# A change to a kernel

A Trainium2 kernel in raw Bass. Each change is traced through the code before it is run; then its result is given, and at the end why.

## The inputs

From the reference program:

~~~python
D_MODEL = 2048
BATCH = 1
SEQ = 512
DEPTH = 2
DEC_BATCH = 8
DEC_SEQ = 1
PAST_LEN = 4096
PAGE_SIZE = 128
HEAD_DIM = 128
H_HG = 4
H_ML = 6
H_RT = 6
W_HG = H_HG * HEAD_DIM
W_ML = H_ML * HEAD_DIM
W_RT = H_RT * HEAD_DIM
D_MIX = W_HG + W_ML + W_RT
CONV_W = 4
HG_CHUNK = 16
CHUNK = 64
ROPE_BASE = 10000.0
EPS = 1e-6
COL_SIZES = (W_HG, W_HG, W_HG,
             W_ML, W_ML, W_ML, H_ML, H_ML,
             W_RT, W_RT, W_RT,
             D_MIX)
N_IN = sum(COL_SIZES)
kernel_name = 'hymba_hgrn2_mlstm_retnet_step'
_drawn_inputs = setup_inputs
def setup_inputs(seed: int = 0) -> dict:
    key = jax.random.key(seed)
    ks = jax.random.split(key, 24)
    def nrm(k, shape, s):
        return s * jax.random.normal(k, shape, dtype=jnp.float32)
    return {
        'x_prompt': nrm(ks[0], (BATCH, SEQ, D_MODEL), 1.0),
        'x_sample': nrm(ks[1], (DEC_BATCH, DEC_SEQ, D_MODEL), 1.0),
        'state_hgrn': nrm(ks[2], (DEPTH, DEC_BATCH, H_HG, HEAD_DIM, HEAD_DIM), 0.5),
        'state_mlstm_C': nrm(ks[3], (DEPTH, DEC_BATCH, H_ML, HEAD_DIM, HEAD_DIM), 0.5),
        'state_mlstm_n': nrm(ks[4], (DEPTH, DEC_BATCH, H_ML, HEAD_DIM), 0.5),
        'state_mlstm_m': nrm(ks[5], (DEPTH, DEC_BATCH, H_ML), 1.0),
        'state_mlstm_conv': nrm(ks[6], (DEPTH, DEC_BATCH, CONV_W - 1, 2 * W_ML), 1.0),
        'state_ret': nrm(ks[7], (DEPTH, DEC_BATCH, H_RT, HEAD_DIM, HEAD_DIM), 0.5),
        'c_prompt': nrm(ks[8], (BATCH, D_MODEL), 1.0),
        'c_sample': nrm(ks[9], (DEC_BATCH, D_MODEL), 1.0),
        'g_norm': 1.0 + nrm(ks[10], (DEPTH, D_MODEL), 0.02),
        'w_ada': nrm(ks[11], (DEPTH, D_MODEL, 3 * D_MODEL), 0.5 * D_MODEL ** -0.5),
        'b_ada': nrm(ks[12], (DEPTH, 3 * D_MODEL), 0.02),
        'w_in': nrm(ks[13], (DEPTH, D_MODEL, N_IN), D_MODEL ** -0.5),
        'hgrn_lb': nrm(ks[14], (DEPTH, W_HG), 1.0),
        'mlstm_conv_w': nrm(ks[15], (DEPTH, CONV_W, 2 * W_ML), CONV_W ** -0.5),
        'mlstm_conv_b': nrm(ks[16], (DEPTH, 2 * W_ML), 0.02),
        'mlstm_b_i': nrm(ks[17], (DEPTH, H_ML), 0.1),
        'mlstm_b_f': jnp.linspace(3.0, 6.0, H_ML, dtype=jnp.float32)[None, :] + nrm(ks[18], (DEPTH, H_ML), 0.1),
        'mlstm_skip': 1.0 + nrm(ks[19], (DEPTH, W_ML), 0.02),
        'w_gn': 1.0 + nrm(ks[20], (DEPTH, D_MIX), 0.02),
        'w_out': nrm(ks[21], (DEPTH, D_MIX, D_MODEL), D_MIX ** -0.5),
        'g_final': 1.0 + nrm(ks[22], (D_MODEL,), 0.02),
    }
def setup_inputs(seed=0):
    import zlib
    import numpy as np
    out = dict(_drawn_inputs(seed))
    spreads = {}
    factors = {'mlstm_skip': 8.0, 'w_gn': 8.0, 'g_final': 2.826}
    for name, (base, spread) in spreads.items():
        noise = np.random.default_rng([zlib.crc32(name.encode()), seed]).standard_normal(out[name].shape)
        drawn = base * np.exp(spread * noise) if base else spread * noise
        out[name] = __import__('jax').numpy.asarray(drawn.astype(out[name].dtype))
    for name, factor in factors.items():
        out[name] = (out[name] * factor).astype(out[name].dtype)
    return out
~~~

## The kernel

This version passes the check below. Parts that the changes do not touch are left out, as marked.

~~~python
from contextlib import ExitStack
import numpy as np
import concourse.bass as bass
from concourse import mybir
F32 = mybir.dt.float32
F32R = mybir.dt.float32r
U8 = mybir.dt.uint8
ALU = mybir.AluOpType
ACT = mybir.ActivationFunctionType
P = 128
DEPTH, D, T, NS, HD = 2, 2048, 512, 8, 128
KB = D // P
TOK = T + NS
# ... lines 14 to 18 left out
NH = H_HG + H_ML + H_RT
# ... lines 20 to 31 left out
ADA_N = 512
ADA_GROUPS = 2 * D // ADA_N
ADA_K = 2
ADA_PIECES = KB // ADA_K
ADA_SLOTS = 5
ADA_PAIRS = ADA_GROUPS * ADA_PIECES // 2
ADA_LATE = 2
# ... lines 39 to 43 left out
TILES = 4 * NH + KB
R_GN, R_SKIP, R_CW = 0, NH, NH + H_ML
R_CB = R_CW + CONV_W * 2 * H_ML
R_NORM = R_CB + 2 * H_ML
R_LB = R_NORM + KB
N_PRM = R_LB + DEPTH * H_HG
# ... lines 50 to 53 left out
C_PAIR = C_ONE + 128
# ... lines 55 to 57 left out
GR = 98
# ... lines 59 to 101 left out
def program(nc, x_prompt, x_sample, st_hg, st_c, st_n, st_m, st_conv, st_rt, c_prompt, c_sample, g_norm,
# ... lines 103 to 105 left out
    with ExitStack() as ctx:
# ... lines 107 to 111 left out
        mx = ctx.enter_context(nc.psum_tensor("mx", [P, 4, 512], F32))
# ... lines 113 to 132 left out
        qd, dt = sb("qd", P, T), sb("dt", P, T)
# ... lines 134 to 168 left out
        mod = sb("mod", P, 3 * KB, 9)
        ag = sb("ag", P, KB, 9)
# ... lines 171 to 182 left out
        y_kept = nc.dram_tensor("y_kept", [DEPTH, P, KB * TOK], F32, kind="Internal").ap()
        rows_kept = nc.dram_tensor("rows_kept", [DEPTH, 2 * H_ML, T], F32, kind="Internal").ap()
# ... lines 185 to 188 left out
        pair = cst[0:GR, C_PAIR:C_PAIR + 2]
# ... lines 190 to 201 left out
        hi_done, lo_done = sem("hi_done"), sem("lo_done")
# ... lines 203 to 213 left out
        prm_tr, prm_taken = sem("prm_tr"), sem("prm_taken")
        ada_taken, ada_sum = sem("ada_taken"), sem("ada_sum")
# ... lines 216 to 223 left out
        vs = {n: sem("v_" + n) for n in ("qk", "a", "chain", "ss", "ho", "blk", "lev", "pred",
                                         "conv_q", "conv_k", "ls", "lsz", "r", "qd", "osc", "nrow", "kw", "d1", "var")}
# ... lines 226 to 265 left out
            at = (levf if s < 3 else xv)[:, first:first + 2 * ADA_N]
            return at.rearrange("p (k n) -> p k n", k=ADA_K)
        def ada_quarter(pair):
            return 3 + pair * 53 // 29 if pair < ADA_PAIRS - ADA_LATE else 4 * KB - 6
        def loads_of(piece):
            return piece_slot[:piece].count(piece_slot[piece])
        def session_of(h, x):
            return 3 * (h - FIRST_ML) + x
        def head_of(l, h):
            kind = KINDS[h]
            i = KINDS[:h].count(kind)
            return kind, i, i + l * COUNT[kind], l * NH + h, l * TILES + 4 * h
        def same_parity(g):
            l, h = divmod(g, NH)
            return sum(KINDS[x % NH] == KINDS[h] and x % 2 == g % 2 for x in range(g + 1))
        def o_ready(e, l, kb):
            if kb < LOW_FIRST:
                e.wait_ge(o_lo_first, l * LOW_FIRST + kb + 1)
            else:
                e.wait_ge(o_lo, l * (KB - LOW_FIRST) + kb - LOW_FIRST + 1)
        def high_of(t):
            return whi_third if t % TILES == 2 else whi[:, t % 2, :]
        def ht(g, j):
            return g * 4 + j + 3
        block = ctx.enter_context(nc.Block())
        @block.sync
        def _(e):
            def load(t, par, src):
                e.wait_ge(lo_done, t - 1)
                for b in range(2):
                    e.dma_start(raw[:, 2 * par + b, :].rearrange("p (k n) -> p k n", k=KB // 2),
                                src[:, b * KB // 2:(b + 1) * KB // 2, :]).then_inc(raw_in[par], 16)
            def params(l):
                for r0, r1, src in (
                        (R_GN, R_SKIP, w_gn[l].rearrange("(r d) -> r d", d=HD)),
                        (R_SKIP, R_CW, skip[l].rearrange("(r d) -> r d", d=HD)),
                        (R_CW, R_CB, conv_w[l].rearrange("j (r d) -> (j r) d", d=HD)),
                        (R_CB, R_NORM, conv_b[l].rearrange("(r d) -> r d", d=HD)),
                        (R_NORM, R_LB, g_norm[l].rearrange("(r d) -> r d", d=HD)),
                        (R_LB, N_PRM, hgrn_lb.rearrange("l (r d) -> (l r) d", d=HD))):
# ... lines 306 to 313 stand in the diff
                                    w_in[l].rearrange("(k p) n -> p k n", p=P)[:, b * KB // 2:(b + 1) * KB // 2, col:col + HD]
                                    ).then_inc(raw_in[j], 16)
            def first_piece(p):
                at = piece_at[piece_slot[p]]
                earlier = [x for x in range(p) if piece_slot[x] == piece_slot[p]]
                if earlier:
                    e.wait_ge(piece_used, earlier[-1] + 1)
                elif piece_slot[p] in (6, 7, 8, 9):
                    e.wait_ge(xt_ready, KB)
                wa = w_ada[0].rearrange("(k p) n -> p k n", p=P)
                if p < KB:
                    src, dst = wa[:, p, 0:D], at
                else:
                    b, k = divmod(p - KB, KB // 2)
                    src = wa[:, 2 * k:2 * k + 2, D + b * D // 2:D + (b + 1) * D // 2]
                    dst = at.rearrange("p (k n) -> p k n", k=2)
                e.dma_start(dst, src).then_inc(piece_in[piece_slot[p]], 16)
            e.dma_start(cst[:], cst_d).then_inc(const_in, 16)
            e.dma_start(crow[0:1, :], c_prompt).then_inc(c_in, 16)
            e.dma_start(crow[1:9, :], c_sample).then_inc(c_in, 16)
            e.dma_start(srow, x_sample.rearrange("b t d -> (b t) d")).then_inc(x_in, 16)
            e.dma_start(xrow, x_prompt[0].rearrange("(b p) d -> p b d", p=P)).then_inc(x_in, 16)
            for p in range(FIRST_PIECES):
                first_piece(p)
                if p == 5:
                    params(0)
                if p == 11:
                    e.dma_start(levf[:, 0:LEVELS * 128], lm_d).then_inc(lm_in, 16)
                if p == 17:
                    e.wait_ge(piece_used, 2)
                    first_tiles(0)
            for l in range(DEPTH):
                wi = w_in[l].rearrange("(k p) n -> p k n", p=P)
                wo = w_out[l].rearrange("(k p) n -> p k n", p=P)
                if l:
                    e.wait_ge(gsem["v2"], l)
                e.dma_start(gw[:], wi[:, :, COL_GATES:COL_GATES + 2 * H_ML]).then_inc(gates_in, 16)
                e.dma_start(gb[0:H_ML, 0:1], b_i[l].rearrange("(h a) -> h a", a=1)).then_inc(gates_in, 16)
                e.dma_start(gb[H_ML:2 * H_ML, 0:1], b_f[l].rearrange("(h a) -> h a", a=1)).then_inc(gates_in, 16)
                e.dma_start(m6[:], st_m[l].rearrange("b h -> h b"), allow_slow_non_contiguous=True).then_inc(gates_in, 16)
# ... lines 354 to 400 left out
                else:
                    e.wait_ge(ada_used, ADA_GROUPS * ADA_PIECES)
# ... lines 403 to 454 left out
                t = l * TILES + 4 * NH
                e.wait_ge(y_saved, (l + 1) * 16)
                def y_load(n):
                    if n < 2:
                        e.wait_ge(vs["qk"], (l + 1) * NH)
                    elif n < 6:
                        e.wait_ge(head_done, (l + 1) * NH + 1)
                    else:
                        e.wait_ge(out_added, l * KB + n - 3)
                    e.dma_start(y_tile(n), y_kept[l, :, n * TOK:(n + 1) * TOK]).then_inc(y_first[n] if n < 2 else y_in[n % 4], 16)
                def ada_load(piece):
                    if piece == 4:
                        e.wait_ge(out_added, l * KB + 2)
                    if piece >= ADA_SLOTS:
                        e.wait_ge(ada_used, piece - ADA_SLOTS + 1)
                    n, s = divmod(piece, ADA_PIECES)
                    e.dma_start(ada_slot(piece), w_ada[1].rearrange("(k p) n -> p k n", p=P)
                                [:, ADA_K * s:ADA_K * (s + 1), n * ADA_N:(n + 1) * ADA_N]).then_inc(adb_in[piece % ADA_SLOTS], 16)
                def ada_loads(first, quarters):
                    if l:
                        return first
                    upto = min(2 * sum(ada_quarter(p) < quarters for p in range(ADA_PAIRS)) + ADA_SLOTS, 2 * ADA_PAIRS)
                    for piece in range(first, upto):
                        ada_load(piece)
                    return max(first, upto)
                y_load(0)
                y_load(1)
                load(t + 2, 0, wo[:, :, 2 * P:3 * P])
                store(NH - 1)
                for n in range(2, 6):
                    y_load(n)
                if l == 0:
                    for piece in range(4):
                        ada_load(piece)
                loaded = 4
                load(t + 3, 1, wo[:, :, 3 * P:4 * P])
                if l == 0:
                    ada_load(4)
                    loaded = 5
                for n in range(2, KB):
                    if 6 <= n + 3 < KB:
                        y_load(n + 3)
                    loaded = ada_loads(loaded, 4 * n - 5)
                    if n + 2 < KB:
# ... lines 499 to 507 stand in the diff
                fin_freed(e, last - 1)
                fin_freed(e, last)
                if b == 4:
                    e.dma_start(y_s.rearrange("b t d -> (b t) d"), ysrow).then_inc(out_st, 16)
                else:
                    e.dma_start(y_p[0, b * P:(b + 1) * P, :], yrow[:, b, :]).then_inc(out_st, 16)
            e.wait_ge(out_st, 80)
            e.wait_ge(stored, 16 * (stores_before(DEPTH * NH) - 1))
        @block.gpsimd
        def _(e):
            def low(t, par):
                e.wait_ge(hi_done, t + 1)
                if t % TILES == 2:
                    e.wait_ge(tile_done, t - 1)
                w = raw[:, 2 * par:2 * par + 2, :].rearrange("p a b -> p (a b)")
                for c in range(LOW_CUT):
                    cs = slice(c * KB * P // LOW_CUT, (c + 1) * KB * P // LOW_CUT)
                    last = e.tensor_tensor(wlo[:, par, cs], w[:, cs], high_of(t)[:, cs].bitcast(F32), ALU.subtract)
                last.then_inc(lo_done, 1)
            def low_o(l, kb):
                e.wait_ge(o_hi, l * KB + kb + 1)
                e.tensor_tensor(hl[:, kb, :], o[:, kb, :], hh[:, kb, :].bitcast(F32), ALU.subtract).then_inc(o_lo, 1)
            for l in range(DEPTH):
                for j in range(2):
                    low(l * TILES + j, j)
                for i in range(0, NH):
                    for j in range(2, 6 if i + 1 < NH else 5):
                        low(i * 4 + (l * TILES + j), j % 2)
                for kb in range(LOW_FIRST, 12):
                    low_o(l, kb)
                low(l * TILES + 4 * NH + 1, 1)
                for kb in range(12, KB):
                    low_o(l, kb)
                for n in range(2, KB):
                    low(l * TILES + 4 * NH + n, n % 2)
        @block.tensor
        def _(e):
            def quarter(par, part, ready=None, parts=4):
                for kb in range(KB // parts * part, KB // parts * (part + 1)):
# ... lines 547 to 576 left out
            def norm(n):
                if n:
                    e.wait_ge(prm_taken, 4)
                for m, src in enumerate((zw, z)):
                    e.wait_ge(sq_acc, 2 * n + m + 1)
                    for b in range(2):
                        last = e.matmul(mx[:, 2 + b if n == 0 else 3 * b, 0:HALF], ones, src[:, b * HALF:(b + 1) * HALF],
                                        start=(m == 0), stop=(m == 1))
                last.then_inc(sq_sum, 1)
            for l in range(DEPTH):
                t0 = l * TILES
# ... lines 588 to 635 left out
                def ada_columns(n, at, bank, before):
                    e.wait_ge(ada_taken, before + n + 1)
                    for c in range(4):
                        last = e.matmul(mx[:, bank, (4 * n + c) * 9:(4 * n + c) * 9 + 9],
                                        at[n % 2][:, c * P:(c + 1) * P], ssum, start=True, stop=True)
                    last.then_inc(ada_sum, 1)
                def ada_pair(pair):
                    n = pair // 4
                    if pair == 0:
                        e.wait_ge(gate_ready, 1)
                    if n >= 2 and pair % 4 == 0:
                        e.wait_ge(ada_taken, n - 1)
                    for piece in (2 * pair, 2 * pair + 1):
                        e.wait_ge(adb_in[piece % ADA_SLOTS], 16 * (piece // ADA_SLOTS + 1))
                        for j in range(ADA_K):
                            kb = ADA_K * (piece % ADA_PIECES) + j
                            r = 32 * (kb % 4)
                            last = e.matmul(mx[r:r + 32, n % 2, :], sct[:, kb, :], ada_slot(piece)[:, j, :],
                                            start=(kb < 4), stop=(kb >= KB - 4))
                        last.then_inc(ada_used, 1)
                    if n and pair % 4 == 1:
                        ada_columns(n - 1, (qd, dt), 2, 0)
                if l == 0:
                    for p in range(27):
# ... lines 660 to 662 left out
                        if p == 12:
                            norm(0)
# ... lines 665 to 668 left out
                def tile_wait(t, j, g):
                    e.wait_ge(lo_done, t + 1)
                    e.wait_ge(taken, g * 4 + (j + 1))
                def tile(t, j, g, hooks):
                    tile_wait(t + j, j, g)
                    for part in range(8):
                        last = quarter(j % 2, part, parts=8)
                        if part == 7:
                            last.then_inc(tile_done, 1)
                        elif part % 2 and j == 3 and g % NH == NH - 1:
                            last.then_inc(z_quarter, 1)
                        for hook in hooks.get(part, ()):
                            hook()
                def third(t, g):
                    e.wait_ge(hi_done, t + 1)
                    for m, (w, x) in enumerate(((whi_third, hh), (whi_third, hl), (wlo[:, 0, :], hh))):
                        if m == 2:
                            e.wait_ge(lo_done, t + 1)
# ... lines 687 to 715 left out
                    e.wait_ge(gsem["both"], l + 1)
# ... lines 717 to 732 left out
                def hooks_of(h):
# ... lines 734 to 765 left out
                        def scores():
# ... lines 767 to 769 left out
                            if kind == "ml":
                                e.wait_ge(as_["cvo"], n + 1)
                                e.wait_ge(as_["dt"], n + 1)
                                e.wait_ge(vs["qd"], n + 1)
# ... lines 774 to 777 left out
                        def level_scores(vs_range):
                            def run():
                                for lv in vs_range:
# ... lines 781 to 788 left out
                                    for c in range(NC):
                                        for b in range(1 if lv + 1 == LEVELS else 2):
# ... lines 791 to 793 left out
                                            query = x1[:, PAD + t0_:PAD + t0_ + 64] if lv < 0 else qd[:, t0_:t0_ + 64]
# ... lines 795 to 812 left out
                        def outputs():
                            e.wait_ge(vs["ss"], g + 1)
                            w = HD + 1 if kind == "ml" else HD
                            for c in range(NC):
                                out = mx[:, c, 0:w]
                                last = e.matmul(out, a[:, c, :], vt[:, c, 0:w], start=True, stop=(c == 0))
                                if c:
                                    last = e.matmul(out, qd[:, c * CH:(c + 1) * CH], st[:, c - 1, 0:w], start=False, stop=True)
# ... lines 821 to 857 left out
                for h in range(NH):
# ... lines 859 to 867 left out
                    if h >= FIRST_ML:
                        for j, part, x in ((0, 7, 0), (1, 3, 1), (1, 7, 2)):
                            own[j][part] = own[j].get(part, ()) + (lambda x=x: gate_session(h, x),)
# ... lines 871 to 876 left out
                def out_part(n, part):
                    if part == 0:
                        e.wait_ge(lo_done, t0 + 4 * NH + n + 1)
                        if n >= 2:
                            e.wait_ge(out_added, l * KB + n - 1)
                        else:
                            e.wait_ge(taken, (l + 1) * NH * 4 + n + 1)
                    last = quarter(n % 2, part, (lambda kb: o_ready(e, l, kb)) if n == 0 else None)
                    if part == 3:
                        last.then_inc(tile_done, 1)
                for n in range(2):
                    for part in range(3):
                        out_part(n, part)
                        if (n, part) == (1, 0):
                            late[5][0]()
                            for c in range(4):
                                last = tr(mx[:, 0, c * P:(c + 1) * P], gate_sum[:, c, :], P)
                            last.then_inc(gate_tr, 1)
                def out_pass(m):
                    if m == 0:
                        e.wait_ge(hi_done, t0 + 4 * NH + 3)
                        e.wait_ge(out_added, l * KB + 1)
                    if m == 2:
                        e.wait_ge(lo_done, t0 + 4 * NH + 3)
                    w, x = ((whi, hh), (whi, hl), (wlo, hh))[m]
                    for kb in range(KB):
                        for b in range(2):
                            last = e.matmul(pj[:, b, 0:HALF], w[:, 0, kb * P:(kb + 1) * P], x[:, kb, b * HALF:(b + 1) * HALF],
                                            start=(kb == 0 and m == 0), stop=(kb == KB - 1 and m == 2))
                    if m == 2:
                        last.then_inc(tile_done, 1)
                for n in range(KB):
                    for part in range(0 if n > 1 else 3, 3 if n == 2 else 4):
                        if n == 2:
                            out_pass(part)
                        else:
                            out_part(n, part)
                        if l == 0 and (n, part) == (10, 3):
                            e.wait_ge(gate_ready, 1)
                            params_next()
                        if l == 0:
                            for pair in range(ADA_PAIRS):
# ... lines 919 to 928 stand in the diff
                if i >= 7:
                    fin_freed(e, i - 7)
                n = NS if b == 4 else P
                for c in range(4):
                    src = o[:, 4 * m + c, T:TOK] if b == 4 else o[:, 4 * m + c, b * P:(b + 1) * P]
                    last = tr(fin_bank(i)[0:n, c * P:(c + 1) * P], src, P)
                last.then_inc(fin_t, 1)
            for i in range(3):
                if i == 2:
                    e.wait_ge(out_added, DEPTH * KB - 1)
                turned(i)
            e.wait_ge(fin_acc, 1)
            for b in range(4):
                e.matmul(mx[:, 3, b:b + 1], zw[:, b * P:(b + 1) * P], ones[:, 0:1], start=True, stop=True)
            e.matmul(mx[0:NS, 3, 4:5], zw[:, T:TOK], ones[:, 0:1], start=True, stop=True).then_inc(fin_sum, 1)
            e.wait_ge(out_added, DEPTH * KB)
            for i in range(3, len(FIN)):
                turned(i)
        @block.scalar
        def _(e):
            def act(out, in_, func, **kw):
                return e.activation(out, in_, func, **kw)
            e.preload_act_table_set("natural_log_exp_and_others")
            e.drain().then_inc(taken, 2)
            e.wait_ge(sct_ready, 1)
            c_cols, c_log = t1[:, 0:9 * KB], t2[:, 0:9 * KB]
            act(c_cols, mx[:, 2, 0:9 * KB], ACT.Copy)
            act(c_log, mx[:, 2, 0:9 * KB], ACT.Abs)
            e.drain()
            act(c_log, c_log, ACT.Exp, scale=-1.0)
            e.drain()
            act(c_log, c_log, ACT.Ln, bias=1.0).then_inc(silu_log, 1)
            e.wait_ge(silu_sig, 1)
            act(c_log, c_log, ACT.Exp).then_inc(silu_exp, 1)
            e.wait_ge(sct_ready, 2)
            act(o[:, :, T:TOK], mx[:, 3, 0:NS * KB].rearrange("p (k s) -> p k s", s=NS), ACT.Copy).then_inc(sct_taken, 1)
            for kb in range(KB):
                e.wait_ge(xt_ready, kb + 1)
                act(o[:, kb, 0:T], pj[:, kb % 4, :], ACT.Copy).then_inc(xt_taken, 1)
            def high(t, half, par, used=True):
                e.wait_ge(raw_in[par], half * 32)
                if used:
                    e.wait_ge(tile_done, t - 1)
                act(high_of(t), raw[:, 2 * par:2 * par + 2, :].rearrange("p a b -> p (a b)"), ACT.Copy).then_inc(hi_done, 1)
            def high_o(l, kb):
                act(hh[:, kb, :], o[:, kb, :], ACT.Copy).then_inc(o_hi, 1)
            def norm(n):
                e.wait_ge(sq_sum, n + 1)
                for b in range(2):
                    act(t3[:, b * HALF:(b + 1) * HALF], mx[:, 2 + b if n == 0 else 3 * b, 0:HALF], ACT.Ln, scale=1.0 / D, bias=eps)
                e.drain()
                act(t3[:], t3[:], ACT.Exp, scale=-0.5).then_inc(rs_made, 1)
            def params(bank):
                act(prm[:], mx[:, bank, 0:N_PRM], ACT.Copy).then_inc(prm_taken, 1)
                act(bia[:], mx[:, bank, 128:128 + N_BIAS], ACT.Copy).then_inc(prm_taken, 1)
            def block_take(b):
                e.wait_ge(piece_used, KB + b * KB // 2)
                if b == 0:
                    act(zw[:, 0:T], mx[:, 0, :], ACT.Copy).then_inc(block_taken, 1)
                else:
                    act(z[:, 2 * (b - 1) * P:2 * b * P], mx[:, 2 - b, 0:2 * P], ACT.Copy).then_inc(block_taken, 1)
            def ada_take(n, at, banks, before):
                e.wait_ge(ada_used, (before + n + 1) * ADA_PIECES)
                if n >= 2:
                    e.wait_ge(ada_sum, before + n - 1)
                act(at[n % 2][:, 0:512], banks[:, n % 2, :], ACT.Copy).then_inc(ada_taken, 1)
            for l in range(DEPTH):
                if l == 0:
                    e.wait_ge(prm_tr, 1)
                    params(1)
                    norm(0)
                    block_take(0)
                    for j in range(2):
                        high(j, 1, j, False)
                    block_take(1)
# ... lines 1004 to 1011 stand in the diff
                    if l == 0 and kb == 7:
                        block_take(2)
                    if kb == KB - 1:
                        high(l * TILES + 2, l * TILES // 2 + 2, 0, False)
                if l:
                    e.wait_ge(lb_diff, 1)
                    act(lbc[:, 2, :], lbc[:, 2, :], ACT.Exp, scale=-1.0)
                    e.drain()
                    act(lbc[:, 2, :], lbc[:, 2, :], ACT.Ln, bias=1.0).then_inc(lb_ln, 1)
                    e.wait_ge(lb_log, 1)
                    act(lbv[:], lbc[:, 0:2, :], ACT.Exp).then_inc(lb_exp, 1)
                def gate_logs():
                    e.wait_ge(gsem["proj"], l + 1)
                    e.wait_ge(y_saved, (l + 1) * 16)
                    for j in range(4):
                        last = act(g_both[:, j * QUART:(j + 1) * QUART], mx[32 * j:32 * j + 2 * H_ML, 0, 0:QUART], ACT.Identity,
                                   bias=gb[0:2 * H_ML, 0:1])
                    last.then_inc(gsem["both"], 1)
                    e.wait_ge(gsem["rows"], l + 1)
                    act(g_f.rearrange("p (b t) -> p b t", b=2), mx[0:H_ML, 1:3, 0:HALF], ACT.Copy)
                    e.drain()
                    act(g_log, g_f, ACT.Abs)
                    e.drain()
                    act(g_log, g_log, ACT.Exp, scale=-1.0)
                    e.drain()
                    act(g_log, g_log, ACT.Ln, bias=1.0).then_inc(gsem["a1"], 1)
                def gate_exps():
                    e.wait_ge(gsem["v1"], l + 1)
                    act(iw6, iw6, ACT.Exp)
                    act(g_src[:, 0:T], g_src[:, 0:T], ACT.Exp)
                    act(g_floor[:, 0:T], g_floor[:, 0:T], ACT.Exp, scale=-1.0)
                    act(g4[:, 2, :], g4[:, 2, :], ACT.Exp)
                    act(g8[:, 0:2, :], g8[:, 4:6, :], ACT.Exp)
                    act(g8[:, 2, :], g8[:, 3, :], ACT.Exp, scale=-1.0).then_inc(gsem["a2"], 1)
                def head(h):
                        kind, i, n, g, t0 = head_of(l, h)
                        hc = hc2[:, g % 2]
                        def take(j, dst, off, scale=1.0, swapped=None):
                            t = t0 + j
                            src = (mx[:, 0], mx[:, 1]) if (h, j) == (0, 2) else (pj[:, 2 * (j % 2)], pj[:, 2 * (j % 2) + 1])
# ... lines 1052 to 1062 left out
                            elif j == 0:
# ... lines 1064 to 1107 left out
                        elif kind == "ml":
# ... lines 1109 to 1161 left out
                for n in range(2, KB + 2):
                    if n < KB:
                        t = l * TILES + 4 * NH + n
                        high(t, t // 2 + 1, n % 2)
                    if l == 0:
# ... lines 1167 to 1169 left out
                        for j in range(ADA_GROUPS - 1):
                            if (ada_quarter(4 * j + 3) + 6) // 4 == n - 1:
                                ada_take(j, (qd, dt), mx, 0)
# ... lines 1173 to 1184 left out
        def _(e):
            def tt(out, a_, b_, op):
                return e.tensor_tensor(out, a_, b_, op)
            def ts(out, a_, s1, s2, op0, op1=None):
                return e.tensor_scalar(out, a_, s1, s2, op0, op1) if op1 is not None else e.tensor_scalar(out, a_, s1, None, op0)
            def stt(out, a_, s, b_, op0, op1):
                return e.scalar_tensor_tensor(out=out, in0=a_, scalar=s, in1=b_, op0=op0, op1=op1)
            def bc(ap, axis, n):
                return ap.unsqueeze(axis).broadcast_to([*ap.shape[:axis], n, *ap.shape[axis:]])
            def absolute(out, a_):
                return stt(out, a_, -1.0, a_, ALU.mult, ALU.max)
            def chunk_sums(out, a_, r):
                for c in range(NC):
                    cs = slice(c * CH, (c + 1) * CH)
                    e.tensor_tensor_scan(out[:, cs], ones[r, :], a_[:, cs], 0.0, ALU.mult, ALU.add)
            M, A_, S_, MAX, MIN = ALU.mult, ALU.add, ALU.subtract, ALU.max, ALU.min
            e.memset(sct[:], 0.0)
            e.memset(g4[:], 0.0)
            e.memset(bag[:], 1.0)
            e.memset(apart[:], 0.0)
            e.memset(eps, EPS)
            e.memset(gs[:], 1.0)
            e.memset(nr2[:], 0.0)
            e.memset(mx[:], 0.0)
            e.drain().then_inc(init_done, 1)
            e.sem_inc(head_done, 1)
            e.wait_ge(silu_log, 1)
            c_cols, c_log = t1[:, 0:9 * KB], t2[:, 0:9 * KB]
            stt(c_log, c_cols, 0.0, c_log, MIN, S_)
            e.drain().then_inc(silu_sig, 1)
            e.wait_ge(silu_exp, 1)
            tt(sct[:, :, 0:9], c_cols.rearrange("p (k s) -> p k s", s=9), c_log.rearrange("p (k s) -> p k s", s=9), M)
            e.drain().then_inc(sct_made, 1)
            def square(n, add=True):
                tt(zw[:] if n == 0 else z[:], o[:, n, :], o[:, n, :], M)
                e.drain()
                if n and add:
                    tt(zw[:], zw[:], z[:], A_)
                    e.drain()
            e.wait_ge(sct_taken, 1)
            for kb in range(KB):
                e.wait_ge(xt_taken, kb + 1)
                square(kb, kb < KB - 1)
                if kb >= KB - 2:
                    e.sem_inc(sq_acc, 1)
            for l in range(DEPTH):
                bias2 = bc(bia[:, 0:3 * KB], 2, 9)
                prm2 = bc(prm[:, R_NORM:R_NORM + KB], 2, 9)
                if l == 0:
                    e.wait_ge(lm_in, 16)
                    ts(lmask[:], levf[:, 0:LEVELS * 128], 0.5, None, ALU.is_gt).then_inc(lm_taken, 1)
                    e.wait_ge(prm_taken, 2)
                    e.wait_ge(block_tr, 1)
# ... lines 1238 to 1252 stand in the diff
                    tt(hs_all, o[:, :, T:TOK], bc(t3[:, T:TOK], 1, KB), M)
                    e.drain()
                e.memset(x0[:, 0:PAD], 0.0)
                e.memset(x1[:, 0:PAD], 0.0)
                for part in range(2):
                    ks = slice(8 * part, 8 * part + 8)
                    if l == 0:
                        e.wait_ge(block_tr, part + 2)
                        tt(mod[:, KB + 8 * part:KB + 8 * part + 8, :],
                           mx[:, 3, 2 * P * part:2 * P * (part + 1)].rearrange("p (k x) -> p k x", x=32)[:, :, 0:9],
# ... lines 1263 to 1268 stand in the diff
                    tt(hs, hs, bc(t3[:, T:TOK], 1, 8) if l else ag[:, ks, 1:9], M)
                    e.drain()
                    tt(hs, hs, mod[:, ks, 1:9], A_)
                    e.drain()
                    e.tensor_copy(hh[:, ks, T:TOK], hs)
                    e.drain()
                    tt(hl[:, ks, T:TOK], hs, hh[:, ks, T:TOK].bitcast(F32), S_)
                    e.drain().then_inc(hs_ready, 1)
                    for kb in range(8 * part, 8 * part + 9):
                        if 8 * part < kb < 8 * part + 8:
                            stt((t1, t2)[kb % 2][:, 0:T], o[:, kb, 0:T], ag[:, kb, 0:1], t3[:, 0:T], M, M).then_inc(hn_ready, 1)
                        if kb > 8 * part:
                            e.wait_ge(h_hi, l * KB + kb)
                            stt(hl[:, kb - 1, 0:T], (t1, t2)[(kb - 1) % 2][:, 0:T], mod[:, kb - 1, 0:1],
                                hh[:, kb - 1, 0:T].bitcast(F32), A_, S_).then_inc(h_ready, 1)
                        e.drain()
                lb0, lb1 = prm[:, R_LB:R_LB + H_HG], prm[:, R_LB + H_HG:R_LB + 2 * H_HG]
                if l == 0:
                    e.memset(lbc[:, 0, :], -1e30)
                    e.memset(lbc[:, 1, :], 0.0)
                    e.memset(lbv[:, 0, :], 0.0)
                    e.memset(lbv[:, 1, :], 1.0)
                else:
                    tt(lbc[:, 2, :], lb0, lb1, S_)
                    tt(sm[:, 0:4], lb0, lb1, MAX)
                    e.drain()
                    absolute(lbc[:, 2, :], lbc[:, 2, :])
                    tt(sm[:, 4:8], lb1, sm[:, 0:4], S_)
                    tt(sm[:, 8:12], lb0, sm[:, 0:4], S_)
                    e.drain().then_inc(lb_diff, 1)
                    e.wait_ge(lb_ln, 1)
                    tt(lbc[:, 0, :], sm[:, 4:8], lbc[:, 2, :], S_)
                    tt(lbc[:, 1, :], sm[:, 8:12], lbc[:, 2, :], S_)
                    e.drain().then_inc(lb_log, 1)
                    e.wait_ge(lb_exp, 1)
                def gate_scans():
                    e.wait_ge(gsem["a1"], l + 1)
                    stt(g_f, g_f, 0.0, g_log, MIN, S_)
                    e.drain()
                    chunk_sums(g_b, g_f, slice(0, H_ML))
                    e.tensor_tensor_scan(g_m[:, 0:T], g_f[:, 0:T], g_i[:, 0:T], 0.0, A_, MAX)
                    tt(g8[:, 6, :], g_f[:, T:TOK], m6[:], A_)
# ... lines 1311 to 1313 left out
                def gate_logarithms():
# ... lines 1315 to 1323 left out
                    tt(g4[:, 2, :], g4[:, 1, :], g4[:, 0, :], A_)
                    tt(iw6.rearrange("p (c t) -> p c t", c=NC), r6.rearrange("p (c t) -> p c t", c=NC),
                       bc(g4[:, 0, :], 2, CH), A_)
                    tt(g_src[:, 0:T].rearrange("p (c t) -> p c t", c=NC), g_u[:, 0:T].rearrange("p (c t) -> p c t", c=NC),
                       bc(g4[:, 1, :], 2, CH), A_)
# ... lines 1329 to 1349 left out
                def gate_sums(h):
                    if h >= FIRST_ML:
                        e.wait_ge(gate_used, l * SESSIONS + min(session_of(h, 3), SESSIONS))
                    for x in range(3 if h >= FIRST_ML else 0):
                        session = session_of(h, x)
                        if session < SESSIONS:
                            block, src = session // 8, mx[:, 3, x * P:(x + 1) * P]
                            if session % 8:
                                tt(gate_sum[:, block, :], gate_sum[:, block, :], src, A_)
# ... lines 1359 to 1361 left out
                for h in range(NH):
# ... lines 1363 to 1369 left out
                        def log_sigmoid(dst, src, name):
                            stt(dst, src, 0.0, dst, MIN, S_)
                            e.drain().then_inc(vs[name], 1)
                        def blocks(src, dst):
                            tt(dst.rearrange("p (s d) -> p s d", s=2), bc(src, 1, 2), bc(pair, 2, HD), M)
                        def rope(j, dst):
# ... lines 1376 to 1380 left out
                            tt(dst[:], dst[:], turned[:], A_)
                            e.drain()
                        def conv(j, dst, name):
# ... lines 1384 to 1387 left out
                            ts(dst[:, 0:T], src[:, 0:T], w[0], cb, M, A_)
                            ts(dst[:, T:TOK], old[:, :, 0], w[0], cb, M, A_)
                            for m in range(1, CONV_W):
                                e.drain()
                                stt(dst[:, 0:T], src[:, m:m + T], w[m], dst[:, 0:T], M, A_)
                                x = old[:, :, m] if m < PAD else src[:, PAD + T:PAD + TOK]
                                stt(dst[:, T:TOK], x, w[m], dst[:, T:TOK], M, A_)
                            e.drain().then_inc(vs[name], 1)
                        if kind == "rt":
# ... lines 1397 to 1400 left out
                            tt(qd[:], q[:, 0:T], hc[:, HC_IN:HC_IN + T], M)
# ... lines 1402 to 1408 left out
                        elif kind == "ml":
                            chunk_decay, token_decay = gcol[:, i, 3, :], gsb[:, i, :]
                            e.wait_ge(rows_in, 32 * (n + 1))
                            tt(dt[:].rearrange("p (c t) -> p c t", c=NC), dt[:].rearrange("p (c t) -> p c t", c=NC),
                               bc(gcol[:, i, 0, :], 2, CH), A_)
                            e.drain()
                            tt(dt[:].rearrange("p (c t) -> p c t", c=NC), dt[:].rearrange("p (c t) -> p c t", c=NC),
                               bc(cst[:, C_NEG:C_NEG + 128], 1, NC), A_)
# ... lines 1417 to 1426 left out
                            tt(qd[:], q[:, 0:T], iw, M)
                            e.drain().then_inc(vs["qd"], 1)
# ... lines 1429 to 1431 left out
                            stt(k[:], t2[:], SCALE, t4[:], M, M)
# ... lines 1433 to 1437 left out
                        else:
# ... lines 1439 to 1447 left out
                            def q_step(m):
                                w = paired(qd[:], m)
# ... lines 1450 to 1452 left out
                            stt(t2[:], f, 0.0, t1[:], MIN, S_)
# ... lines 1454 to 1457 left out
                            ts(t3[:], t3[:], lbv[:, 1, i:i + 1], lbv[:, 0, i:i + 1], M, A_)
# ... lines 1459 to 1468 left out
                            tt(qd[:], x1[:, PAD:PAD + T], t3[:, 0:T], M)
                            e.drain().then_inc(vs["lev"], 1)
                            e.sem_inc(vs["qk"], 1)
                            for lv in range(LEVELS):
# ... lines 1473 to 1475 left out
                                for x in (-1, 0) if lv == 0 else (lv,):
                                    bank = mx[:, (x + 1) % 4, 0:256].rearrange("p (c t) -> p c t", c=NC)
                                    for b in range(1 if x + 1 == LEVELS else 2):
# ... lines 1479 to 1481 left out
                                        elif x + 1 == LEVELS:
# ... lines 1483 to 1496 left out
                        if kind == "ml":
# ... lines 1498 to 1500 left out
                            stt(nr[0:GR], nr[0:GR], gs[0:GR, i, 0:1], sw[0:GR], M, A_)
                            e.drain().then_inc(vs["nrow"], 1)
                            e.tensor_tensor_reduce(out=t3[0:GR, 0:HD], in0=nr[0:GR], in1=sr[0:GR, 0, :], scale=1.0, scalar=0.0,
                                                   op0=M, op1=A_, accum_out=sm[0:GR, 63:64])
# ... lines 1505 to 1518 left out
                        for c in range(NC):
# ... lines 1520 to 1522 left out
                            else:
                                stt(st[:, c, 0:w], st[:, c - 1, 0:w], chunk_decay[:, c:c + 1], uc, M, A_)
# ... lines 1525 to 1527 left out
                        tt(ss4, ss4, mx[:, 0:4, 256:512], A_)
# ... lines 1529 to 1558 left out
                        else:
                            tt(big[0:GR, 0:256].rearrange("p (s d) -> p s d", s=2),
                               mx[0:GR, 3, 256:512].rearrange("p (s d) -> p s d", s=2), bc(pair, 2, HD), M)
                            e.wait_ge(as_["lgz"], g + 1)
                            log_sigmoid(zw[:], z[:], "lsz")
                            tt(hos[0:GR], big[0:GR, 0:HD], big[0:GR, HD:2 * HD], A_)
# ... lines 1565 to 1573 left out
                        for r, cs in ((slice(0, P), slice(0, NC)), (slice(0, GR), slice(NC, NC + 1))):
                            mean, var = bag[r, cs, 0], bag[r, cs, 1]
                            if kind == "hg":
                                tt(mean, mean, mean, M)
                                e.drain()
                                tt(var, var, mean, A_)
                                e.drain()
                            ts(var, var, EPS, None, A_)
# ... lines 1582 to 1601 left out
                        if kind == "ml":
# ... lines 1603 to 1605 left out
                            stt(t2[:, 0:T], mx[:, 2, :], gain, t2[:, 0:T], M, A_)
                            stt(by_pair(t2[:, T:TOK]), ho_s, gain, by_pair(t2[:, T:TOK]), M, A_)
                            e.drain()
                            tt(dst, t2[:], z[:], M)
                        else:
                            stt(dst[:, 0:T], mx[:, 2, :], gain, z[:, 0:T], M, M)
                            stt(by_pair(dst[:, T:TOK]), ho_s, gain, by_pair(z[:, T:TOK]), M, M)
                        e.drain().then_inc(head_done, 1)
                e.wait_ge(gate_tr, l + 1)
                tt(mod[:, 2 * KB:3 * KB, :], mx[:, 0, :].rearrange("p (k x) -> p k x", x=32)[:, :, 0:9],
                   bc(bia[:, 2 * KB:3 * KB], 2, 9), A_)
                e.drain().then_inc(gate_ready, 1)
                for n in range(KB):
# ... lines 1619 to 1622 left out
                    e.wait_ge(tile_done, l * TILES + 4 * NH + n + 1)
                    gt, yt = mod[:, 2 * KB + n, :], y_tile(n)
                    p0, p1 = pj[:, 2 * (n % 2), 0:HALF], pj[:, 2 * (n % 2) + 1, 0:HALF]
                    stt(o[:, n, 0:HALF], p0, gt[:, 0:1], yt[:, 0:HALF], M, A_)
                    stt(o[:, n, HALF:T], p1[:, 0:T - HALF], gt[:, 0:1], yt[:, HALF:T], M, A_)
                    tt(sm[:, 0:NS], p1[:, T - HALF:HALF], gt[:, 1:9], M)
                    e.drain()
                    tt(o[:, n, T:TOK], yt[:, T:TOK], sm[:, 0:NS], A_)
                    e.drain().then_inc(out_added, 1)
                    square(n, l or n < KB - 1)
                    if l < DEPTH - 1:
# ... lines 1634 to 1641 left out
            for r, cs in ((slice(0, P), slice(0, 4)), (slice(0, NS), slice(4, 5))):
                ts(sm[r, cs], mx[r, 3, cs], 1.0 / D, EPS, M, A_)
# ... lines 1644 to 1652 left out
def _states(b):
    return [(DEPTH, b, H_HG, HD, HD), (DEPTH, b, H_ML, HD, HD), (DEPTH, b, H_ML, HD), (DEPTH, b, H_ML),
            (DEPTH, b, PAD, 2 * W_ML), (DEPTH, b, H_RT, HD, HD)]
# ... lines 1656 to 1670 left out
~~~

## The check

Each version is built for the chip and then run in the instruction-level simulator with its race detector on. The run must end, and the outputs must be finite and agree with the reference within bounds. A version can fail by a data race, a semaphore race, a deadlock, NaN or inf, wrong values, a read of memory that it has not written, or a refusal by the build. The simulator fills memory that was never written with NaN and refuses most reads of bytes that still belong to an earlier tile.

## Change 1, to the kernel above

~~~diff
--- before.py
+++ after.py
@@ -306,8 +306,8 @@
                     e.dma_start(prow[r0:r1, :], src).then_inc(prm_in, 16)
                 e.dma_start(brow[0:3 * KB, :], b_ada[l].rearrange("(r d) -> r d", d=HD)).then_inc(prm_in, 16)
                 e.dma_start(brow[3 * KB:N_BIAS, :], g_final.rearrange("(r d) -> r d", d=HD)).then_inc(prm_in, 16)
-            def first_tiles(l):
-                for j in range(2):
+            def first_tiles(l, tiles=(0, 1)):
+                for j in tiles:
                     col = COLS[KINDS[0]][j]
                     for b in range(2):
                         e.dma_start(raw[:, 2 * j + b, :].rearrange("p (k n) -> p k n", k=KB // 2),
@@ -499,9 +499,9 @@
                         load(t + n + 2, n % 2, wo[:, :, (n + 2) * P:(n + 3) * P])
                     if n == 4 and l + 1 < DEPTH:
                         params(l + 1)
-                    if n == KB - 1 and l + 1 < DEPTH:
-                        e.wait_ge(lo_done, (l + 1) * TILES)
-                        first_tiles(l + 1)
+                    if n >= KB - 2 and l + 1 < DEPTH:
+                        e.wait_ge(lo_done, (l + 1) * TILES - (KB - 1 - n))
+                        first_tiles(l + 1, (n - KB + 2,))
                     loaded = ada_loads(loaded, 4 * n - 2)
             for b in (0, 4, 1, 2, 3):
                 last = FIN.index((b, 3))
@@ -919,10 +919,10 @@
                                 if n > 1 and ada_quarter(pair) == 4 * n + part - 6 + (n == 2):
                                     ada_pair(pair)
                 if l == 0:
-                    for pair in range(ADA_PAIRS - ADA_LATE, ADA_PAIRS):
-                        ada_pair(pair)
+                    ada_pair(ADA_PAIRS - 2)
                     norm(1)
-                    ada_columns(ADA_GROUPS - 1, (qd, dt), 2, 0)
+                    ada_pair(ADA_PAIRS - 1)
+                    ada_columns(ADA_GROUPS - 1, (qd, dt), 1, 0)
             def turned(i):
                 b, m = FIN[i]
                 e.wait_ge(fin_n, 4 * m + 4)
@@ -1004,8 +1004,8 @@
                 else:
                     for j in range(2):
                         high(l * TILES + j, l * TILES // 2 + 1, j)
+                    norm(l)
                     ada_take(ADA_GROUPS - 1, (qd, dt), mx, 0)
-                    norm(l)
                 for kb in range(KB):
                     e.wait_ge(hn_ready, l * KB + kb + 1)
                     act(hh[:, kb, 0:T], (t1, t2)[kb % 2][:, 0:T], ACT.Identity, bias=mod[:, kb, 0:1]).then_inc(h_hi, 1)
@@ -1238,15 +1238,16 @@
                     tt(mod[:, 0:KB, :], mx[:, 2, :].rearrange("p (k x) -> p k x", x=32)[:, :, 0:9], bias2[:, 0:KB], A_)
                     e.wait_ge(rs_made, 1)
                 else:
-                    e.wait_ge(ada_sum, ADA_GROUPS)
+                    adds = mx[:, 2, 0:18 * KB].rearrange("p (k s) -> p k s", s=9)
+                    e.wait_ge(ada_sum, ADA_GROUPS - 1)
                     e.wait_ge(prm_taken, 4)
-                    tt(mod[:, 0:2 * KB, :], mx[:, 2, 0:18 * KB].rearrange("p (k s) -> p k s", s=9), bias2[:, 0:2 * KB], A_)
-                    e.drain()
-                    stt(ag[:], mod[:, KB:2 * KB, :], 1.0, prm2, A_, M)
+                    tt(mod[:, 0:2 * KB - 4, :], adds[:, 0:2 * KB - 4], bias2[:, 0:2 * KB - 4], A_)
+                    e.drain()
+                    stt(ag[:, 0:KB - 4], mod[:, KB:2 * KB - 4, :], 1.0, prm2[:, 0:KB - 4], A_, M)
                     e.drain()
                 hs_all = t4[:, 0:KB * NS].rearrange("p (k s) -> p k s", s=NS)
                 if l:
-                    tt(hs_all, o[:, :, T:TOK], ag[:, :, 1:9], M)
+                    tt(hs_all[:, 0:KB - 4], o[:, 0:KB - 4, T:TOK], ag[:, 0:KB - 4, 1:9], M)
                     e.drain()
                     e.wait_ge(rs_made, l + 1)
                 else:
@@ -1263,6 +1264,14 @@
                            bias2[:, KB + 8 * part:KB + 8 * part + 8], A_)
                         e.drain()
                         stt(ag[:, ks], mod[:, KB + 8 * part:KB + 8 * part + 8, :], 1.0, prm2[:, ks], A_, M)
+                        e.drain()
+                    elif part:
+                        e.wait_ge(ada_sum, ADA_GROUPS)
+                        tt(mod[:, 2 * KB - 4:2 * KB, :], mx[:, 1, 9 * (2 * KB - 4):18 * KB].rearrange("p (k s) -> p k s", s=9), bias2[:, 2 * KB - 4:2 * KB], A_)
+                        e.drain()
+                        stt(ag[:, KB - 4:KB], mod[:, 2 * KB - 4:2 * KB, :], 1.0, prm2[:, KB - 4:KB], A_, M)
+                        e.drain()
+                        tt(hs_all[:, KB - 4:KB], o[:, KB - 4:KB, T:TOK], ag[:, KB - 4:KB, 1:9], M)
                         e.drain()
                     hs = hs_all[:, ks]
                     stt(t1[:, 0:T], o[:, 8 * part, 0:T], ag[:, 8 * part, 0:1], t3[:, 0:T], M, M).then_inc(hn_ready, 1)
~~~

### Trace

1. The hunks, in order.
   - `first_tiles` gains `tiles=(0, 1)`. It touches `raw` and `raw_in[j]`.
   - The loop of output tiles calls it at n = 14 and n = 15 with one tile each, waiting on `lo_done`.
   - Tensor: after pair 30 comes `norm(1)` (banks 0 and 3), then pair 31 (bank 1), then `ada_columns(7)`, which now goes to bank 1 instead of 2.
   - Scalar: `norm(l)` now precedes `ada_take(7)`.
   - Vector, first part: it waits for `ada_sum` 7, takes `mod` 0:28 from bank 2, `ag` 0:12 and `hs_all` 0:12.
   - Vector, part 1 of layer 1: it waits for `ada_sum` 8, takes `mod` 28:32 from bank 1, then `ag` and `hs_all` 12:16.

2. Constants. KB = 16, ADA_GROUPS = 4096/512 = 8, ADA_PIECES = 8 and ADA_PAIRS = 32. Pairs 28 to 31 form group 7 and land in bank 7 % 2 = 1. TILES = 4·16 + 16 = 80.

3. `first_tiles` at n = 14, l = 0. The wait is `lo_done >= 80 - 1 = 79`, and the tile is 14 - 16 + 2 = 0, so `raw[:, 0:2]` is overwritten. Does anyone still read those bytes? The last tile in that half is output tile n = 14, number t = 78. Its `low` gives the 79th increment, and `low` waits `hi_done, t + 1`, so Scalar's read of it is finished too. Only GpSimd increments `lo_done`, in queue order. At n = 15 the wait is 80 and `raw[:, 2:4]` is written, whose last tile is number 79. The default `(0, 1)` keeps the early `first_tiles(0)` as it was.

4. `raw_in[0]` receives 32 more at n = 14. Can a pending load on it mix with these? Tile 78's load was complete before its `high` ran, and that precedes `lo_done` 79. Tile 79's load uses `raw_in[1]`, and tile 1 of the next layer waits until it has been consumed. No overlap on either semaphore.

5. Could the new wait at n = 14 stall the ada loads and close a cycle? Before it, `ada_loads(…, 51)` loads up to 2·27 + 5 = 59 pieces. Piece 58 waits for `ada_used` 54, which means pair 26 is done. Pair 26 has quarter 3 + 26·53//29 = 50, which is n = 14, part 0, after Tensor's own wait `lo_done >= 79`. So 79 is already met. The second call, with 54, goes to 61 pieces. It needs 56 uses, that is pair 27 at quarter 52 (n = 14, part 2), whose pieces 54 and 55 are loaded. At n = 15 the first call, with 55, loads up to 63, waiting for 58 uses (pair 28, quarter 54, n = 15 part 0). That already needs `lo_done` 80. The last call, with 58, counts 30 pairs and is clipped to 64; piece 63 waits for 59 uses, from pair 29. The loads end without a cycle.

6. Tensor. Does `norm(1)` in the middle of group 7 spoil the partial sum in bank 1? `mx[:, 2 + b if n == 0 else 3 * b, 0:HALF]` gives banks 0 and 3. The Trainium skill's PSUM page limits the clearing by a first matmul to its own 2 KiB bank, so bank 1's bits survive. Pair 31 then handles kb 12 to 15 with `start=(kb < 4)` false and adds properly.

7. Bank 0 still held group 6. Pair 29 (`pair % 4 == 1`) calls `ada_columns(6)`, which waits `ada_taken, 7`, so Scalar's read of bank 0 has completed. Pair 29's quarter is 56, in the main loop at n = 15, ahead of `norm(1)`. For a params take, `norm` keeps `prm_taken, 4`. The bank that `params_next` uses is not printed.

8. `ada_columns(7, …, 1, 0)` writes columns (28 + c)·9, thus 252 to 287 of bank 1, with `start=True`. It overwrites part of group 7's sums, so has Scalar read them? It waits `ada_taken, 8`, incremented by `ada_take(7)`, whose copy takes the whole of `mx[:, 1]` into `dt`. Scalar's read and Tensor's write of bank 1 are ordered.

9. Cycle between Scalar and Tensor: Scalar's `norm(1)` waits `sq_sum` 2, given by Tensor between pairs 30 and 31. Then `ada_take(7)` waits `ada_used` 64 from pair 31, which waits only for loads. Then `ada_columns(7)` gets `ada_taken` 8. Tensor's `norm(1)` depends on `sq_acc` 3 and 4 from Vector's squares; their increments for layer 0 are in lines left out and are not altered. The `dt` overwrite still waits `ada_sum` 6, so group 5's columns have been read from it. The chain runs forward.

10. Vector's first part reads bank 2, columns 0 to 251, after `ada_sum` 7. Meanwhile Tensor writes banks 0, 3 and 1, and Scalar reads 0, 3 and 1. No engine meets Vector in bank 2. Its destinations `mod`, `ag` and `t4` were formerly also ordered behind `ada_taken` 8; now behind `ada_taken` 7. Group 6's take comes in Scalar's loop at n = 15, since (52 + 6)//4 = 14 = n - 1, after all heads, so Scalar's uses of these buffers in the heads are already behind it.

11. `x0`, `x1`, `hh`, `hl`, `t1` and `t2` are written after `rs_made` 2. That follows `sq_sum` 2, which follows every output tile on Tensor. `norm(1)` moved before pair 31 only, and pair 31 reads `sct` and its slots, none of them rewritten here.

12. Do reads in part 0 reach an undone entry? `ag` is used for kb 0 to 7 and `mod` for 0 to 7, all in the first takes: `ag[:, 0:12]` comes from `mod[:, 16:28]`. `hs` is `hs_all[:, 0:8]`, also ready.

13. Part 1 with l = 1 takes `elif part`. Columns 9·28 = 252 to 288 give 36 = 4·9 elements, matching `mod[:, 28:32]` and `bias2[:, 28:32]`. Then `ag[:, 12:16]` and `hs_all[:, 12:16]` follow, each with a drain between. The first use of `ag[:, 8, 0:1]` and of `hs_all[:, 8:16]` comes afterwards. Each instruction has at most one PSUM input, as VectorE needs.

14. Can Tensor overwrite bank 1 before Vector's read after `ada_sum` 8? The first printed layer 1 use of bank 1 is the take of (h, j) = (0, 2), filled by `third`. It needs all sixteen blocks of `hh` and `hl`, and blocks 8 to 15 are made by Vector after that read and its drain. Lines 588 to 635 are left out, so an early transpose there cannot be examined. `dt` is rewritten for a head only after Vector passed `ada_sum` 8 and the products exist.

15. Forecast. No printed line leaves a wait unmet or an access unordered. The riskiest new access is the write of group 7's columns into bank 1 over its own sums. `e.wait_ge(ada_taken, before + n + 1)` closes it on Tensor's side, and `e.wait_ge(ada_sum, ADA_GROUPS)` on Vector's. The version is expected to pass, with the left-out opening of layer 1 as the remaining doubt.

Verdict before the run: it passes the check (chance of passing: 90 in 100).

### Result

The version passed the check. It also gave the right result on a Trainium2 chip.

## Why change 1 passed

A near version failed with a data race:

~~~text
PsumBankConflict: PSUM bank conflict (core 0): PE WRITE(mx) and the earlier DVE READ(mx) both use PSUM bank 6, partitions 0-31, and nothing orders them: the earlier instruction is DVE instruction #1251 and engine PE is only synchronized with DVE instructions through #1250.
Prior Instruction I-26999 : DVE TensorTensor wait:S[prm_taken]>=4 out=[dt.float32@mod_set:[[432, 128], [1, 252]]] in=[dt.float32@mx_set+1024:[[2048, 128], [1, 252]], dt.float32@bia_set:[[64, 128], [1, 28], [0, 9]]] op=AluOpType.add 
[cut]
~~~

From that version to this one:

~~~diff
--- before.py
+++ after.py
@@ -923,5 +923,5 @@
                     norm(1)
                     ada_pair(ADA_PAIRS - 1)
-                    ada_columns(ADA_GROUPS - 1, (qd, dt), 2, 0)
+                    ada_columns(ADA_GROUPS - 1, (qd, dt), 1, 0)
             def turned(i):
                 b, m = FIN[i]
@@ -1268,9 +1268,10 @@
                     elif part:
                         e.wait_ge(ada_sum, ADA_GROUPS)
-                        tt(mod[:, 2 * KB - 4:2 * KB, :], adds[:, 2 * KB - 4:2 * KB], bias2[:, 2 * KB - 4:2 * KB], A_)
+                        tt(mod[:, 2 * KB - 4:2 * KB, :], mx[:, 1, 9 * (2 * KB - 4):18 * KB].rearrange("p (k s) -> p k s", s=9), bias2[:, 2 * KB - 4:2 * KB], A_)
                         e.drain()
                         stt(ag[:, KB - 4:KB], mod[:, 2 * KB - 4:2 * KB, :], 1.0, prm2[:, KB - 4:KB], A_, M)
                         e.drain()
                         tt(hs_all[:, KB - 4:KB], o[:, KB - 4:KB, T:TOK], ag[:, KB - 4:KB, 1:9], M)
+                        e.drain()
                     hs = hs_all[:, ks]
                     stt(t1[:, 0:T], o[:, 8 * part, 0:T], ag[:, 8 * part, 0:1], t3[:, 0:T], M, M).then_inc(hn_ready, 1)
~~~

The easiest place to break is bank 2 of `mx`. Vector now reads it after `e.wait_ge(ada_sum, ADA_GROUPS - 1)`, that is 7, while Tensor still has group 7's columns to write. In the kernel before the change, `e.wait_ge(ada_sum, ADA_GROUPS)` held Vector's read until Tensor's last bank 2 write was complete.

What keeps this version right is `ada_columns(ADA_GROUPS - 1, (qd, dt), 1, 0)`: the last columns go to bank 1, and Vector reads them from `mx[:, 1, ...]` after `ada_sum` 8. Tensor's overwrite of bank 1 waits `ada_taken` 8, after Scalar has copied the sums out.

The near version wrote those columns to bank 2. Its message names Vector's 252-element read into `mod` at `mx_set+1024` (1024 = 2 · 512, so bank 2 of `mx`; PSUM bank 6). The unordered PE write is cut from the message; that `ada_columns` call is the only Tensor line that differs between the two versions, and the read that the message names is unchanged. The columns differ (0 to 251 against 252 to 287), yet the bank is shared. The rule comes from the PSUM skill page and the message: different engines' accesses to one bank and quadrant must be ordered, whatever the address. The drain added after the `hs_all` product is a separate difference; its effect alone was not run.

The trace in hindsight. The forecast was right. Step 10 decided it: "No engine meets Vector in bank 2", with steps 8 and 15 ordering bank 1 on Tensor's and Vector's sides.

Step 14 is false in "blocks 8 to 15 are made by Vector": Scalar writes `hh[:, kb, 0:T]` with `act(..., ACT.Identity, ...)` after `hn_ready`; Vector makes `hl` and the sample columns. The ordering still holds, since `hn_ready` for those blocks follows Vector's bank 1 read.

Step 11's "none of them rewritten here" rested on left-out lines, because the definition of `xv` is not printed. Steps 9 and 14 also leaned on left-out lines, for the `sq_acc` increments and the opening of layer 1. The clean run found no race there.

To carry over. When a consumer's wait is lowered so that it starts before the producer's last matmul group, check that the remaining writes go to another PSUM bank, since disjoint columns of one bank do not separate two engines.
